# A change to a kernel

A Trainium2 kernel in raw Bass. Each change is traced through the code before it is run; then its result is given, and at the end why.

## The inputs

From the reference program:

~~~python
D_MODEL = 1024
BATCH = 1
SEQ = 256
DEPTH = 2
GRID_W = 64
CTX_LEN = 256
EPS = 1e-6
N_MOD = 6
HEAD_DIM = 64
N_Q_HEADS = 8
N_KV_HEADS = 2
Q_PER_KV = N_Q_HEADS // N_KV_HEADS
WINDOW = 128
ATTN_BLOCK = 128
BAND = 3 * ATTN_BLOCK
ROPE_BASE = 10000.0
FNET_GROUPS = 4
FNET_GROUP_DIM = 128
FNET_WIDTH = FNET_GROUPS * FNET_GROUP_DIM
HYENA_WIDTH = 512
HYENA_ORDER = 2
SHORT_CONV = 3
FILTER_EMB = 33
FILTER_BANDS = (FILTER_EMB - 1) // 2
FILTER_HIDDEN = 64
DECAY_TARGET = 1e-2
FAST_DECAY_PCT = 0.3
SLOW_DECAY_PCT = 1.5
ATTN_WIDTH = N_Q_HEADS * HEAD_DIM
KV_WIDTH = N_KV_HEADS * HEAD_DIM
N_BRANCHES = 3
Q_OFF = 0
K_OFF = Q_OFF + ATTN_WIDTH
V_OFF = K_OFF + KV_WIDTH
F_OFF = V_OFF + KV_WIDTH
H_OFF = F_OFF + FNET_WIDTH
G_OFF = H_OFF + (HYENA_ORDER + 1) * HYENA_WIDTH
IN_WIDTH = G_OFF + N_BRANCHES * D_MODEL
N_EXPERTS = 16
N_GROUPS = 4
EXPERTS_PER_GROUP = N_EXPERTS // N_GROUPS
TOP_K = 2
EXPERT_FF = 1024
EXPERT_BLOCK = 128
~~~

The reference program's inputs, by name, type and shape:

~~~text
x: float32 [1, 256, 1024]
c: float32 [1, 1024]
ctx: float32 [1, 256, 1024]
c_ctx: float32 [1024]
w_mod: float32 [2, 1024, 6144]
b_mod: float32 [2, 6144]
norm_mix: float32 [2, 1024]
norm_ffn: float32 [2, 1024]
w_in: float32 [2, 1024, 5888]
attn_sink: float32 [2, 8]
conv_w: float32 [2, 3, 1536]
conv_b: float32 [2, 1536]
filt_w1: float32 [2, 33, 64]
filt_b1: float32 [2, 64]
filt_freq: float32 [2, 64]
filt_w2: float32 [2, 64, 64]
filt_b2: float32 [2, 64]
filt_w3: float32 [2, 64, 2048]
hyena_bias: float32 [2, 2, 512]
w_branch_attn: float32 [2, 512, 1024]
w_branch_fnet: float32 [2, 512, 1024]
w_branch_hyena: float32 [2, 512, 1024]
w_out: float32 [2, 1024, 1024]
w_router: float32 [1024, 16]
b_router: float32 [16]
w_exp_gate: float32 [2, 16, 1024, 1024]
w_exp_up: float32 [2, 16, 1024, 1024]
w_exp_down: float32 [2, 16, 1024, 1024]
norm_final: float32 [1024]
~~~

## The kernel

This version passes the check below. Parts that the changes do not touch are left out, as marked.

~~~python
from contextlib import ExitStack
import numpy as np
import concourse.bass as bass
from concourse import mybir
F32 = mybir.dt.float32
F32R = mybir.dt.float32r
I32 = mybir.dt.int32
ALU = mybir.AluOpType
ACT = mybir.ActivationFunctionType
AX = mybir.AxisListType
P = 128
D = 1024
KB = D // P
SEQ = 256
DEPTH = 2
# ... lines 16 to 20 left out
HY = 512
CH = 512
# ... lines 23 to 47 left out
K_ID, K_TRI, K_ONE = 0, 128, 256
# ... lines 49 to 51 left out
K_MASK = K_ROPE + 2 * 4 * HD
K_EXP = K_MASK + 2 * 512
# ... lines 54 to 59 stand in the diff
    return [tb for tb in range(4) if tb not in tokens_of(l)]
def early_blocks(l):
# ... lines 62 to 65 left out
    T = tokens_of(l)
    out = [("row", 0), ("row", 1)] if l == 0 else [("row", 0)]
    for tb in T:
# ... lines 69 to 83 left out
def plan_jobs(l):
    T = tokens_of(l)
    S = list(range(len(T) // 2))
# ... lines 87 to 96 left out
        for tb in T:
            job("act", "in", l, c, tb)
        for tb in late_rows(l) if c == "x2" else ():
            for half in range(2):
                job("dve", "hT", l, 0, tb, half)
    for tb in T:
        job("act", "in", l, "q", tb)
    for tb in range(4):
        job("act", "in", l, "kv", tb)
    for tb in T:
        job("act", "in", l, "f", tb)
    for tb in range(4):
        job("act", "kT", l, tb)
    for tb in T:
# ... lines 111 to 136 left out
    for tb in T:
# ... lines 138 to 145 left out
    for tb in T:
        for half in range(2):
# ... lines 148 to 172 left out
GROUPS = [(l, part) for l in range(DEPTH) for part in range(3)]
# ... lines 174 to 189 left out
ADDED = {}
for _u in range(2 * KB, 6 * KB):
# ... lines 192 to 198 stand in the diff
    def by_block(a):
        return a.reshape(2, P, -1).transpose(1, 0, 2).reshape(P, -1)
# ... lines 201 to 207 left out
    half = np.pi * (np.outer(255 - 2 * p, 2 * freq + 1) % 2048) / 1024
# ... lines 209 to 213 left out
    for i, at in enumerate((t // 64, t % 64)):
# ... lines 215 to 227 left out
def hybrid_kernel(nc, A, out):
    jobs = [(("fc",), "dve")]
# ... lines 230 to 235 stand in the diff
        jobs += plan_jobs(l)
    order = [n for n, _ in jobs]
    taker = dict(jobs)
    DONE = {n: i + 1 for i, n in enumerate(order)}
    TAKEN, seen = {}, {"act": 0, "dve": 0}
    for n in order:
        seen[taker[n]] += 1
        TAKEN[n] = seen[taker[n]]
# ... lines 244 to 264 left out
        for key, _, _ in mix[n_mix:until]:
# ... lines 266 to 275 left out
    with ctx:
# ... lines 277 to 294 left out
        ones = const[:, K_ONE:K_ONE + P]
# ... lines 296 to 303 left out
        def lent(a, n):
            return ring[:, M + a:M + a + n]
        z = lent(0, 6144).rearrange("p (t c n) -> p t c n", t=4, c=3)
        hT_flat = hT[:, :, :].rearrange("p k n -> p (k n)")
        filt_pm = [[lent(at, 2048).rearrange("p (s t n) -> p s t n", s=2, t=2) for at in (at0, at1)]
                   for at0, at1 in ((0, 3072), (8192, 10240))]
        filt_abs = [[[a.rearrange("p (t n) -> p t n", t=2) for a in two] for two in layer]
                    for layer in (((lent(8704, 1024), lent(2048, 1024)), (lent(9728, 1024), lent(5120, 1024))),
                                  ((hT_flat[:, 2048:3072], hT_flat[:, 0:1024]),
                                   (hT_flat[:, 3072:4096], hT_flat[:, 1024:2048])))]
# ... lines 314 to 320 stand in the diff
        hid = [a.rearrange("p (i n) -> p i n", i=4) for a in (lent(11264, 1024), mixed[:, 2560:3584])]
        pq = lent(11264, 1024).rearrange("p (i n) -> p i n", i=2)
# ... lines 323 to 328 left out
        rnorm = [[filt_abs[0][0][0][:, 1, :], mixed[:, 2560:3072]], [filt_abs[1][0][0][:, 1, :], lent(0, 512)]]
# ... lines 330 to 333 left out
        A_bc, B_bc = scale_shift[:, :, 0, :], scale_shift[:, :, 1, :]
# ... lines 335 to 337 left out
        hrow = work[:, 6144:8192].rearrange("p (i n) -> p i n", i=2)
# ... lines 339 to 416 left out
        tok_no = sb("tok_no", [P, 4])
        most = sb("most", [P, 1], I32)
# ... lines 419 to 425 stand in the diff
        ys_dram = nc.dram_tensor("ys_dram", (P * NE, D), F32, kind="Internal").ap()
        ys_over = [nc.dram_tensor(f"ys_over{l}", (P * NE * OVER_BLOCKS[l], D), F32, kind="Internal").ap()
                   for l in range(DEPTH)]
        h2_of = [nc.dram_tensor(f"h2_dram{l}", (P * len(tokens_of(l)), D), F32, kind="Internal").ap() for l in range(DEPTH)]
        row_tok_of = [nc.dram_tensor(f"row_tok{l}", (P * ROWS_PER_PART, 1), I32, kind="Internal").ap()
# ... lines 431 to 437 left out
        unit_loaded = [sem(f"unit_loaded{i}") for i in range(KB)]
        ride_loaded = [sem(f"ride_loaded{i}") for i in range(3)]
        unit_used = sem("unit_used")
# ... lines 441 to 443 left out
        mod_made = sem("mod_made")
        mm_done = sem("mm_done")
        act_took = sem("act_took")
        dve_took = sem("dve_took")
# ... lines 448 to 452 left out
        ab_loaded = sem("ab_loaded")
        g_loaded = sem("g_loaded")
        squared = sem("squared")
# ... lines 456 to 464 left out
        spec_stored = [sem(f"spec_stored{i}") for i in range(2)]
        spec_loaded = sem("spec_loaded")
        x_loaded = sem("x_loaded")
# ... lines 468 to 478 left out
        ab_second = sem("ab_second")
# ... lines 480 to 489 left out
        conv_done = sem("conv_done")
        spec_ready = sem("spec_ready")
# ... lines 492 to 531 left out
                                                  "st", "got", "pace")} for l in range(DEPTH)]
        ctx.enter_context(nc.allow_non_contiguous_dma(reason="small vectors laid along the partitions"))
# ... lines 534 to 540 stand in the diff
            if g == 1:
                return lent(11264, CH), lent(11264 + CH, CH)
            at = 2048 if g else 4608
            return mixed[:, at:at + CH], mixed[:, at + CH:at + 2 * CH]
        def unit_at(u):
            if u < KB:
                return unit_first[u], unit_loaded[u], 16
            i = unit_buffer(u)
            return unit_ride[i], ride_loaded[i], 16 * (UNITS_IN[i].index(u) + 1)
        def unit_src(u):
            l, part = GROUPS[u // KB]
# ... lines 552 to 604 left out
        def _(sp):
# ... lines 606 to 609 left out
            def conv_weights(l, c):
                if c == 2:
                    sp.wait_ge(conv_done, 3 * T_BEFORE[l] + len(tokens_of(l)))
                w, loaded = conv_w[c % 2], convw_loaded[c % 2]
# ... lines 614 to 629 left out
            for dst, src in filter_weights(0):
                sp.dma_start(dst, src).then_inc(filt_loaded[0], 16)
            for to, w in tap_weights(0):
                sp.dma_start(to, w).then_inc(taps_loaded[0], 16)
            for u in range(KB):
                dst, loaded, _ = unit_at(u)
                sp.dma_start(dst, unit_src(u)).then_inc(loaded, 16)
                if u == 2:
                    sp.dma_start(const[:, 0:K_HY], const_rows[:, 0:K_HY]).then_inc(const_loaded, 16)
            owner[3] = (unit_used, 1)
            n = 0
            for l in range(DEPTH):
                until = layer_start[l + 1] if l + 1 < DEPTH else len(mix)
                while n < until:
# ... lines 644 to 650 left out
                    for half in range(2):
                        wait_place(2 * s + half)
                        part = slice(half * k2, (half + 1) * k2)
                        if key[0] == "b" and key[2] == 0:
                            for g in range(NKV):
                                heads = src[:, 2 * k2 * g + half * k2:2 * k2 * g + (half + 1) * k2, :]
                                sp.dma_start(dst[g * HD:(g + 1) * HD, part, :], heads).then_inc(slot_loaded[2 * s + half], 16)
                        else:
                            sp.dma_start(dst[:, part, :], src[:, part, :]).then_inc(slot_loaded[2 * s + half], 16)
# ... lines 660 to 663 left out
                    if key[0] == "in":
                        seqs = range(len(tokens_of(l)) // 2)
                        if key[2] == "x1":
                            sp.wait_ge(mm_done, DONE[("hT", l, 0, 0, 0)])
                            if l == 0:
                                sp.wait_ge(mod_stored, 64)
# ... lines 670 to 676 stand in the diff
                        elif key[2] == "x2" and not late_rows(l):
                            for s in seqs[1:]:
                                conv_rows(l, 0, s)
                            conv_weights(l, 2)
                        elif key[2] in ("q", "kv") and not late_rows(l):
# ... lines 682 to 687 left out
                def load(e, p):
                    i = position(e, p) % N_RAW
                    if isinstance(e, int) and e == 0 and p < N_RAW:
                        wait_place(i)
                        if i // 2 == 2:
                            sp.wait_ge(mm_done, DONE[("o", l, 1, tokens_of(l)[-1])])
                    else:
                        sp.wait_ge(lo_done, ready_at(e, p) + (l * PER_LAYER - N_RAW))
# ... lines 696 to 709 left out
                sp.wait_ge(dve_took, TAKEN[("tot", l)])
                busiest = sp.value_load(most[0:1, 0:1], min_val=0, max_val=512)
                with sp.If(busiest > P):
                    sp.wait_ge(w_used, (l + 1) * PER_LAYER)
                    if l + 1 == DEPTH:
                        for k in range(2):
                            sp.wait_ge(got_loaded[k], 32 * (l + 1))
# ... lines 717 to 735 left out
        def _(pool):
# ... lines 737 to 744 left out
            def bias_rows(g):
                l, part = GROUPS[g]
# ... lines 747 to 755 left out
            def store_group(g):
                l, part = GROUPS[g]
                pool.wait_ge(mod_made, g + 1)
                for j in range(4):
                    c = 4 * part + j
                    pool.dma_start(mod_dram[l, :, c // 2, (c % 2) * CH:(c % 2 + 1) * CH],
                                   group_stage(g)[0][32 * j:32 * j + 2, :]).then_inc(mod_stored, 16)
            def load_unit(u):
                dst, loaded, _ = unit_at(u)
                earlier = UNITS_IN[unit_buffer(u)]
                before = earlier[earlier.index(u) - 1] if u > earlier[0] else 0
                if before >= (KB if u < 5 * KB else 5 * KB):
                    if before < 2 * KB:
                        pool.wait_ge(unit_used, before + 1)
                    else:
                        pool.wait_ge(unit_added, ADDED[before])
                pool.dma_start(dst, unit_src(u)).then_inc(loaded, 16)
# ... lines 773 to 778 left out
            for r in (0, HALF_ROWS):
                pool.dma_start(hp_dram[:, r, :], zeros).then_inc(zero_stored, 16)
# ... lines 781 to 816 stand in the diff
                    for u in range(KB, KB + 2):
                        load_unit(u)
# ... lines 819 to 834 left out
                pool.wait_ge(y_ready, 2 * (T_BEFORE[l] + len(T)))
# ... lines 836 to 851 left out
                pool.dma_start(x[:, 0:2, :], x_src.rearrange("(t p) n -> p t n", p=P)).then_inc(x_loaded, 16)
                if len(T) > 2:
                    pool.dma_start(x[:, 2:4, :], A["ctx"][0].rearrange("(t p) n -> p t n", p=P)).then_inc(x_loaded, 16)
# ... lines 855 to 876 left out
                first_rows = row_tok_of[l][0:P * NE, :].rearrange("(p m) o -> p (m o)", p=P)
# ... lines 878 to 990 left out
        def _(act):
            took = [0]
            def take(name):
                assert taker[name] == "act" and TAKEN[name] == took[0] + 1, name
                took[0] += 1
                act.wait_ge(mm_done, DONE[name])
                return bank[(DONE[name] - 1) % N_BANK]
# ... lines 998 to 1007 left out
            def squares(ph, tbs, ready):
                for k, tb in enumerate(tbs):
                    ready(k)
                    dump = [hrow[:, i, :] for i in range(2)]
                    if k >= len(dump):
                        act.wait_ge(squared, SQUARES[ph] + k + 1 - len(dump))
                    nc.scalar.activation(dump[k % len(dump)], x[:, tb, :], ACT.Square,
                                         accum_out=stat[:, 0, k:k + 1]).then_inc(squared, 1)
            def square_of(ph, k, tb, out):
                nc.scalar.activation(out, x[:, tb, :], ACT.Square, accum_out=stat[:, 0, k:k + 1]).then_inc(squared, 1)
            def root(ph, at, nt, n=0):
                act.wait_ge(var_ready, ROOTS[ph] + n + 1)
                nc.scalar.activation(stat[:, 2, at:at + nt], stat[:, 1, at:at + nt], ACT.Sqrt).then_inc(root_ready, 1)
            def split_high(key):
                c = SPLIT_NO[key]
                s, v = slot_at[key]
                for q in range(4):
                    act.wait_ge(slot_loaded[2 * s + q // 2], v)
                    if c == 0:
                        act.wait_ge(unit_used, KB)
                    elif key[0] == "o" and key[2] == 1:
                        T = tokens_of(key[1])
                        act.wait_ge(dve_took, TAKEN[("b", key[1], 2, q // 2, T[min(2 * (q % 2) + 1, len(T) - 1)])])
                    else:
                        if q < 3:
                            act.wait_ge(split_used, 3 * (c - 1) + q + 1)
                        else:
                            act.wait_ge(mm_done, DONE[SPLIT[c - 1][1]])
                    cols, n = quarter(key, q)
                    nc.scalar.activation(high_of(key, q)[:, 0:n], ring[:, cols], ACT.Copy).then_inc(split_hi, 1)
                    yield
# ... lines 1039 to 1043 left out
            def transposed(l, tb):
                for half in range(2):
                    b = take(("hT", l, 1, tb, half))
                    nc.scalar.activation(hT[:, 4 * half:4 * half + 4, tb * P:(tb + 1) * P],
                                         b[:, :].rearrange("p (k n) -> p k n", k=4), ACT.Copy)\
                        .then_inc(act_took, 1)
            def logits(l, tb):
                b = take(("r", l, tb))
                nc.scalar.activation(rt[:, 0, tb * NE:(tb + 1) * NE], b[:, 0:NE], ACT.Copy).then_inc(act_took, 1)
# ... lines 1053 to 1059 left out
            def filter_step(l, g):
# ... lines 1061 to 1064 left out
                if g in (2, 3):
                    o = g - 2
                    for sign in (1, 0):
                        for tt in range(2):
                            act.wait_ge(dve_took, TAKEN[("f3", l, o, sign, tt)])
                            nc.scalar.activation(filt_abs[l][o][sign][:, tt, :], filt_pm[l][o][:, sign, tt, :], ACT.Abs)\
                                .then_inc(diff_abs, 1)
                if g in (5, 7):
                    o = g // 7
                    b = take(("fr", l, o))
                    nc.scalar.activation(rnorm[l][o], b[:, :], ACT.Copy).then_inc(act_took, 1)
            for kind, *what in OPENING:
# ... lines 1077 to 1087 stand in the diff
                def rows_high(tb):
                    for half in range(2):
# ... lines 1090 to 1095 stand in the diff
                    act.wait_ge(combined, T_BEFORE[l - 1] + tb + 1)
# ... lines 1097 to 1104 stand in the diff
                    for k, tb in enumerate(T):
                        if k == begin:
                            for _ in range(3):
                                next(ahead)
# ... lines 1109 to 1115 left out
                        nc.scalar.activation(hstage[:, i % 2, :], b[:, :], ACT.Copy).then_inc(act_took, 1)
                        act.wait_ge(act_took, took[0])
# ... lines 1118 to 1135 left out
                for tb in T:
                    b = take(("in", l, "q", tb))
                    if tb < 2:
                        nc.scalar.activation(qrow[:, tb, :], b[:, :], ACT.Copy).then_inc(act_took, 1)
                    else:
                        nc.scalar.activation(qrow[:, tb, :].rearrange("p (j g d) -> p g j d", g=2, j=4),
                                             b[:, :].rearrange("p (g j d) -> p g j d", g=2, j=4), ACT.Copy,
                                             scale=HD ** -0.5).then_inc(act_took, 1)
# ... lines 1144 to 1199 left out
                S = len(T) // 2
# ... lines 1201 to 1260 left out
                loaded = base_loads[l]
                Wb = l * PER_LAYER
                def high(e, p):
# ... lines 1264 to 1380 left out
        def _(dve):
            steps = [0]
            took = [0]
            def link(ins):
                steps[0] += 1
                ins.then_inc(dve_step, 1)
                dve.wait_ge(dve_step, steps[0])
            def take(name):
                assert taker[name] == "dve" and TAKEN[name] == took[0] + 1, name
                took[0] += 1
                dve.wait_ge(mm_done, DONE[name])
                return bank[(DONE[name] - 1) % N_BANK]
            def TT(o, a, b, op):
                return nc.vector.tensor_tensor(o, a, b, op)
            def modulation(g):
                part = GROUPS[g][1]
# ... lines 1397 to 1409 left out
            def add_unit(l, br, kind, q):
# ... lines 1411 to 1414 left out
                src, loaded, v = unit_at(u)
# ... lines 1416 to 1428 left out
            def hidden_layer(l, n):
# ... lines 1430 to 1436 left out
                dve.wait_ge(dve_took, took[0])
# ... lines 1438 to 1459 left out
            def tap_norm(l, o):
                b = take(("fn", l, o))
                nc.vector.reciprocal(rcol[l][:, o, :], b[:, 0:4]).then_inc(dve_took, 1)
                dve.wait_ge(dve_took, took[0])
                TT(norm_at[l][o], ident.unsqueeze(1).broadcast_to([P, 4, P]),
                   rcol[l][:, o, :].unsqueeze(2).broadcast_to([P, 4, P]), ALU.mult).then_inc(norm_spread, 1)
            def modulated(row, k, tb):
                link(nc.vector.scalar_tensor_tensor(out=row, in0=x[:, tb, :], scalar=stat[:, 3, k:k + 1],
                                                    in1=A_bc[:, tb // 2, :], op0=ALU.mult, op1=ALU.mult))
# ... lines 1469 to 1495 stand in the diff
                elif g in (2, 3):
                    for _ in taps(l, g - 2):
                        pass
                elif g in (4, 6):
                    tap_norm(l, g // 6)
                else:
                    tap_spectra(l, g // 7)
            def inverse_rms(ph, at, nt, n=0):
                cols = slice(at, at + nt)
                s0, s1, s2, s3, s4 = (stat[:, i, cols] for i in range(5))
                dve.wait_ge(squared, SQUARES[ph] + at + nt)
                nc.vector.tensor_scalar(s1, s0, 1.0 / D, EPS, ALU.mult, ALU.add).then_inc(var_ready, 1)
                dve.wait_ge(root_ready, ROOTS[ph] + n + 1)
                link(nc.vector.reciprocal(s3, s2))
                link(TT(s4, s3, s3, ALU.mult))
                link(TT(s4, s4, s1, ALU.mult))
                link(nc.vector.tensor_scalar(s4, s4, -0.5, 1.5, ALU.mult, ALU.add))
                link(TT(s3, s3, s4, ALU.mult))
            def split_low(key):
                for q in range(4):
                    dve.wait_ge(split_hi, 4 * SPLIT_NO[key] + q + 1)
# ... lines 1517 to 1529 stand in the diff
            nc.vector.tensor_copy(fcol, b[:, 0:3 * DEPTH].rearrange("p (i l) -> p l i", l=DEPTH)).then_inc(dve_took, 1)
            dve.wait_ge(dve_took, took[0])
# ... lines 1532 to 1540 stand in the diff
                    modulation(*what)
            dve.wait_ge(small_loaded, N_SMALL)
            link(nc.vector.tensor_copy(tok_no[:, :], tok_id[:, :]))
            def low_parts(l, tb, half, name, lo, in_sem, v):
                b = take(name)
                dve.wait_ge(in_sem, v)
                TT(lo[:, tb, 4 * half:4 * half + 4, :], back_to_front(b, tb),
                   hT_hi[:, 4 * half:4 * half + 4, tb * P:(tb + 1) * P].bitcast(F32), ALU.subtract).then_inc(dve_took, 1)
            def low_rows(l, tb):
                if l and tb < 2:
                    dve.wait_ge(x_stored[tb], 16)
# ... lines 1552 to 1573 stand in the diff
                for tb in late_rows(l):
                    next(low)
                    dve.wait_ge(mm_done, DONE[("hT", l, 0, tb - 2, 1)])
                    modulated(hrow[:, tb % 2, :], tb, tb)
# ... lines 1578 to 1583 left out
            def combine_last(l, k, tb):
# ... lines 1585 to 1589 left out
                dve.wait_ge(combined, T_BEFORE[l] + k + 1)
            def combine(l, k, tb):
# ... lines 1592 to 1594 left out
                dve.wait_ge(scaled, T_BEFORE[l] + k + 1)
# ... lines 1596 to 1600 left out
                dve.wait_ge(combined, T_BEFORE[l] + k + 1)
            def rotate(row, tb, nh, j):
# ... lines 1603 to 1608 left out
                TT(t0, row.rearrange("p (h d) -> p h d", h=nh), cos, ALU.mult).then_inc(dve_step, 1)
# ... lines 1610 to 1620 left out
            for l in range(DEPTH):
# ... lines 1622 to 1691 left out
                else:
# ... lines 1693 to 1702 left out
                    for c, name in ((1, "q"), (2, "kv")):
                        conv = convolve(c)
                        low = split_low(("in", l, name))
                        for k in range(nt):
                            next(low)
                            if c == 2 and k == nt - 1:
                                next(ahead)
                            next(conv)
                    turn_queries(ahead)
# ... lines 1712 to 1717 stand in the diff
                link(nc.vector.tensor_scalar(minus_sink, sink[:, l, :], -1.0, None, ALU.mult))
                def heads_of(a, j):
# ... lines 1720 to 1728 left out
                for i in range(len(pairs) + 3):
                    if i < len(pairs):
# ... lines 1731 to 1740 left out
                        dve.wait_ge(dve_took, took[0])
# ... lines 1742 to 1750 left out
                dve.wait_ge(dve_took, took[0])
# ... lines 1752 to 1754 left out
                S = nt // 2
                def weigh_spectrum(o, s):
                    for half in range(2):
# ... lines 1758 to 1764 left out
                        dve.wait_ge(dve_took, took[0])
                        ui = take(("u", l, o, s, (FI0, FI1)[half]))
                        link(TT(hy_tmp[:, 0, :], ui[:, :], im, ALU.mult))
                        TT(hy_tmp[:, 1, :], ui[:, :], re, ALU.mult).then_inc(dve_took, 1)
# ... lines 1769 to 1775 stand in the diff
                    y0, y1 = z[:, 2 * s, 0, :], z[:, 2 * s + 1, 0, :]
                    gate0, gate1 = z[:, 2 * s, 1 + o, :], z[:, 2 * s + 1, 1 + o, :]
                    dve.wait_ge(act_took, TAKEN[("c", l, o, s, 1)])
                    b = take(("c", l, o, s, 0))
                    link(TT(h0, b[:, :], odd, ALU.add))
                    TT(h1, b[:, :], odd, ALU.subtract).then_inc(dve_took, 1)
                    dve.wait_ge(dve_took, took[0])
                    if o == 0:
# ... lines 1784 to 1786 left out
                        TT(y1, h0, h1, ALU.subtract).then_inc(y_ready, 1)
# ... lines 1788 to 1790 left out
                    dve.wait_ge(y_ready, 2 * T_BEFORE[l] + 2 * (o * S + s + 1))
# ... lines 1792 to 1801 left out
                for br in range(3):
# ... lines 1803 to 1810 left out
                    TT(branch_lo[br][:, :, 0:w], branch_T[br][:, :, 0:w], branch_hi[:, :, 0:w].bitcast(F32),
                       ALU.subtract).then_inc(branch_low, 1)
# ... lines 1813 to 1820 left out
                    for n in range(2):
# ... lines 1822 to 1827 left out
                        for tb in T:
# ... lines 1829 to 1832 left out
                            dve.wait_ge(act_took, TAKEN[g])
                            gb = gate_half[n][:, tb, :]
                            m = merged[:, tb, n * CH:(n + 1) * CH]
                            if br == 0:
                                TT(m, b[:, :], gb, ALU.mult).then_inc(dve_took, 1)
                                dve.wait_ge(dve_took, took[0])
                                continue
                            TT(merge_tmp, b[:, :], gb, ALU.mult).then_inc(dve_took, 1)
                            dve.wait_ge(dve_took, took[0])
# ... lines 1842 to 1844 left out
                            else:
                                ins.then_inc(merged_ready, 1)
                                dve.wait_ge(merged_ready, 2 * T_BEFORE[l] + n * nt + T.index(tb) + 1)
# ... lines 1848 to 1858 left out
                dve.wait_ge(x_loaded, (64, 80)[l])
                for k, tb in enumerate(T):
                    for n in range(2):
                        b = take(("o", l, n, tb))
                        link(TT(out_tmp, b[:, :], G_bc[:, tb // 2, n * CH:(n + 1) * CH], ALU.mult))
                        xt = x[:, tb, n * CH:(n + 1) * CH]
                        TT(xt, xt, out_tmp, ALU.add).then_inc(dve_took, 1)
# ... lines 1866 to 1872 stand in the diff
                    return rt[:, i, 0:w16]
                def r4(i):
# ... lines 1875 to 1882 left out
                def low(e, p):
                    pos = position(e, p)
                    dve.wait_ge(hi_done, ready_at(e, p) + Wb)
                    TT(w_lo[:, pos % N_SPLIT, :], raw(pos % N_RAW), w_hi[:, pos % N_SPLIT, :].bitcast(F32),
                       ALU.subtract).then_inc(lo_done, 1)
# ... lines 1888 to 2005 left out
                def low_of(bk, hi, lo, half, par, made, out_sem, v):
                    dve.wait_ge(made, v)
                    part = slice(4 * half, 4 * half + 4)
# ... lines 2009 to 2055 left out
                dve.wait_ge(dve_took, TAKEN[("tot", l)])
# ... lines 2057 to 2071 left out
                if l + 1 < DEPTH:
# ... lines 2073 to 2076 left out
                    for _ in made:
                        pass
                    filter_step(l + 1, 3)
                    filter_step(l + 1, 4)
                    for k in range(2):
                        combine(l, k, T[k])
# ... lines 2083 to 2089 stand in the diff
                    for k, tb in enumerate(T):
                        add_last(l, k, tb)
# ... lines 2092 to 2099 left out
        def _(pe):
            at = [0]
            def begin(*name):
                i = at[0]
                assert order[i] == name, (order[i], name)
                if i >= N_BANK:
                    old = order[i - N_BANK]
                    pe.wait_ge(act_took if taker[old] == "act" else dve_took, TAKEN[old])
                at[0] += 1
                return bank[i % N_BANK]
            def mm(o, a, b, first, last):
                return nc.tensor.matmul(o, a, b, start=first, stop=last)
# ... lines 2112 to 2119 left out
            def modulation():
# ... lines 2121 to 2123 left out
                src, loaded, v = unit_at(u)
                if u == 0:
                    pe.wait_ge(c_ready, 1)
                if k == 0 and g:
                    pe.wait_ge(mod_made, g)
# ... lines 2129 to 2161 left out
            def tap_spectra(l, o):
                for k, (blk, sign) in enumerate(((FR0, 0), (FR1, 0), (FI0, 1), (FI1, 1))):
                    if k == spread_at(l):
                        pe.wait_ge(norm_spread, 2 * l + o + 1)
                        b = begin("fr", l, o)
                        mm(b[:, :], ones, norm_at[l][o].rearrange("p j n -> p (j n)"), True, True).then_inc(mm_done, 1)
                    b = begin("fk", l, o, k)
                    if l in FOLDED:
                        mm(b[:, :], dft[:, k % 2, (FR0, FI0)[k // 2], :], filt_pm[l][o][:, k // 2, k % 2, :], True, True)\
                            .then_inc(mm_done, 1)
                        continue
                    for tt in range(2):
                        ins = mm(b[:, :], dft[:, tt, blk, :], filt_pm[l][o][:, sign, tt, :], tt == 0, tt == 1)
                    ins.then_inc(mm_done, 1)
            def filter_step(l, g):
                if g == 0:
# ... lines 2178 to 2181 left out
                    mm(b[0:64, 0:SEQ], w1[l], feats[l], True, True).then_inc(mm_done, 1)
                elif g == 1:
# ... lines 2184 to 2187 left out
                    mm(b[:, 0:SEQ], w2[l], hid[l][0:64, 2, :], True, True).then_inc(mm_done, 1)
# ... lines 2189 to 2194 left out
                else:
                    tap_spectra(l, g // 7)
            pe.wait_ge(fcol_loaded, 16 * 7)
            b = begin("fc")
            mm(b[:, 0:3 * DEPTH], frows.rearrange("p h n -> p (h n)"), frow_id, True, True).then_inc(mm_done, 1)
            for kind, *what in OPENING:
                if kind == "unit":
# ... lines 2202 to 2207 stand in the diff
                nt = len(T)
                Lb = NE * l
# ... lines 2210 to 2213 left out
                def turn_row(p, k, tb, row):
                    for half in range(2):
# ... lines 2216 to 2219 left out
                        turn(b, row[:, half * 512:(half + 1) * 512], 4).then_inc(mm_done, 1)
# ... lines 2221 to 2313 left out
                for i in range(len(pairs) + 3):
# ... lines 2315 to 2330 left out
                    if i >= 3:
                        tb, j = pairs[i - 3]
                        kb = range(4) if tb < 2 else range(2, 4)
                        pe.wait_ge(act_took, TAKEN[("pt", l, tb, j, 1)])
# ... lines 2335 to 2342 left out
                pe.wait_ge(conv_done, 3 * (T_BEFORE[l] + nt))
                def spectrum(o, s):
                    for blk in (FR0, FI0, FR1, FI1):
                        b = begin("u", l, o, s, blk)
                        if o and blk == FR0:
                            if nt == 2:
                                keep_busy(b, 8)
                            pe.wait_ge(y_ready, 2 * T_BEFORE[l] + 2 * s + 1)
                        if o and blk == FI0:
                            pe.wait_ge(y_ready, 2 * T_BEFORE[l] + 2 * (s + 1))
                        mm(b[:, :], to_freq[:, blk, :], z[:, 2 * s + blk // 2, 0, :], True, True).then_inc(mm_done, 1)
                def halves(o, s):
# ... lines 2355 to 2361 stand in the diff
                        ins.then_inc(mm_done, 1)
                def first_gate(tb):
                    b = begin("g", l, 0, 0, tb)
# ... lines 2365 to 2374 left out
                def turn_y(tb, b):
                    pe.wait_ge(y_ready, 2 * T_BEFORE[l] + nt + T.index(tb) + 1)
# ... lines 2377 to 2620 left out
    for half, pos in ((0, t // 64), (1, t % 64)):
# ... lines 2622 to 2670 left out
~~~

## The check

Each version is built for the chip and then run in the instruction-level simulator with its race detector on. The run must end, and the outputs must be finite and agree with the reference within bounds. A version can fail by a data race, a semaphore race, a deadlock, NaN or inf, wrong values, a read of memory that it has not written, or a refusal by the build. The simulator fills memory that was never written with NaN and refuses most reads of bytes that still belong to an earlier tile. The race detector takes semaphore waits and drains, with what follows from them, as order. Queue order serves between TensorE's matmuls and transposes, except in the row-tile case below; on another engine it does not order a compute instruction's write after an earlier compute instruction's read, whatever the distance. It also counts as data races, when nothing orders them, two engines on one PSUM bank and 32-partition quadrant, reads included; two matmuls from different row tiles of one tiling mode into one bank and quadrant; and two Pool instructions in which different Q7 cores both read or both write the same 16 partitions, the cores being counted from each operand's start partition. A wait on an engine's compute instruction covers its earlier compute instructions. Most reads of SBUF or PSUM bytes last written under another tensor's name are refused, padding included.

## Change 1, to the kernel above

~~~diff
--- before.py
+++ after.py
@@ -54,6 +54,7 @@
 K_END = K_EXP + 64
 FR0, FR1, FI0, FI1 = range(4)
 FOLDED = (0,)
+FOLDS = 4
 def tokens_of(l):
     return [0, 1, 2, 3] if l < DEPTH - 1 else [0, 1]
 def late_rows(l):
@@ -192,7 +193,7 @@
     ADDED[_u] = ADDED.get(_u - 1, 0) + VECTORS[_u // KB]
 OPENING = [("filter", 0, 0), ("filter", 0, 1), ("unit", 0), ("filter", 0, 2), ("unit", 1), ("unit", 2), ("filter", 0, 3),
            ("unit", 3), ("unit", 4), ("filter", 0, 4), ("unit", 5), ("filter", 0, 6), ("unit", 6), ("unit", 7),
-           ("group", 0), ("filter", 0, 5), ("filter", 0, 7)]
+           ("group", 0), ("filter", 0, 5), ("spread",), ("filter", 0, 7)]
 def mirrored_constants():
     p, t, f = np.arange(P), np.arange(SEQ), np.arange(SEQ)
     held = np.concatenate([t[:P], t[:P - 1:-1]])
@@ -230,6 +231,8 @@
     for kind, *what in OPENING:
         if kind == "filter":
             jobs += [(n, filter_taker(n)) for n in filter_jobs(*what)]
+        elif kind == "spread":
+            jobs += [(("bc", j), "act") for j in range(4)]
     for l in range(DEPTH):
         for g in range(FILTER_STEPS if l else 0):
             jobs += [(n, filter_taker(n)) for n in filter_jobs(l, g)]
@@ -314,7 +317,7 @@
         merged = lent(0, 4096).rearrange("p (t n) -> p t n", t=4)
         spectra = lent(6144, 4096).rearrange("p (o b n) -> p o b n", o=2, b=4)
         made_spectra = [spectra, mixed[:, 0:4096].rearrange("p (o b n) -> p o b n", o=2, b=4)]
-        hstages = [lent(at, 1024).rearrange("p (i n) -> p i n", i=2) for at in (6144, 4096)]
+        hstages = [lent(at, 1024).rearrange("p (i n) -> p i n", i=2) for at in (10240, 4096)]
         gate_half = [lent(at, 2048).rearrange("p (t n) -> p t n", t=4) for at in (10240, 8192)]
         merge_tmp = lent(7168, 512)
         out_tmp = lent(7680, 512)
@@ -419,7 +422,7 @@
         pace = fcol[:, 0, 0:2]
         idx_beyond = c_raw[:, 0, :].rearrange("p (i t) -> p i t", i=2).bitcast(I32)
         const_rows, four_rows = (nc.inline_tensor(a, name=n).ap() for n, a in mirrored_constants().items())
-        spec_dram = nc.dram_tensor("spec_dram", (DEPTH, P, 2 * 4 * HY), F32, kind="Internal").ap()
+        spec_dram = nc.dram_tensor("spec_dram", (P, 2 * 4 * HY), F32, kind="Internal").ap()
         x_dram = nc.dram_tensor("x_dram", (P * 2, D), F32, kind="Internal").ap()
         mod_dram = nc.dram_tensor("mod_dram", (DEPTH, 2, 6, D), F32, kind="Internal").ap()
         hp_dram = nc.dram_tensor("hp_dram", (DEPTH * 2, 2 * HALF_ROWS, 3 * HY), F32, kind="Internal").ap()
@@ -534,7 +537,7 @@
         block = ctx.enter_context(nc.Block())
         T_BEFORE = [0, 4]
         SQUARES = [0, 4, 8, 12, 14]
-        ROOTS = [0, 1, 5, 7, 9]
+        ROOTS = [0, 2, 6, 8, 10]
         ROWS_AT = {(0, 0): 0, (0, 1): 4, (1, 0): 8, (1, 1): 12}
         N_SMALL = 16 * 4
         def group_stage(g):
@@ -670,7 +673,7 @@
                                 sp.wait_ge(zero_stored, 64)
                             conv_weights(l, 0)
                             for o in range(2):
-                                sp.wait_ge(spec_stored[o], 16 * (l + 1))
+                                sp.wait_ge(spec_stored[o], 16)
                             conv_weights(l, 1)
                             if not late_rows(l):
                                 conv_rows(l, 0, 0)
@@ -781,36 +784,39 @@
             for l in range(DEPTH):
                 pool.dma_start(row_tok_of[l].rearrange("(p m) o -> p (m o)", p=P), zero_i).then_inc(zero_stored, 16)
             pool.wait_ge(zero_stored, 16 * 4)
+            pool.wait_ge(unit_loaded[5], 16)
+            pool.dma_start(x[:, 0:2, :], A["x"][0].rearrange("(t p) n -> p t n", p=P)).then_inc(x_loaded, 16)
             pool.wait_ge(unit_loaded[6], 16)
-            pool.dma_start(x[:, 0:2, :], A["x"][0].rearrange("(t p) n -> p t n", p=P)).then_inc(x_loaded, 16)
             pool.dma_start(x[:, 2:4, :], A["ctx"][0].rearrange("(t p) n -> p t n", p=P)).then_inc(x_loaded, 16)
             store_group(0)
             pool.wait_ge(mod_stored, 64)
-            for seq, loaded in ((0, ab_loaded), (1, ab_second)):
-                pool.dma_start(A_bc[:, seq, :], mod_dram[0, seq, 1, :].partition_broadcast(P)).then_inc(loaded, 16)
-                pool.dma_start(B_bc[:, seq, :], mod_dram[0, seq, 0, :].partition_broadcast(P)).then_inc(loaded, 16)
+            pool.dma_start(A_bc[:, 1, :], mod_dram[0, 1, 1, :].partition_broadcast(P)).then_inc(ab_second, 16)
+            pool.dma_start(B_bc[:, 1, :], mod_dram[0, 1, 0, :].partition_broadcast(P)).then_inc(ab_second, 16)
             def add_bias(l):
-                pool.wait_ge(spec_loaded, 16 * (l + 1))
+                if l in FOLDED:
+                    pool.wait_ge(spec_ready, FOLDS)
+                else:
+                    pool.wait_ge(spec_loaded, 16)
                 for o in range(2):
                     bias = A["hyena_bias"][l, o].partition_broadcast(P).unsqueeze(1).broadcast_to([P, 2, HY])
                     pool.dma_start(spectra[:, o, 0:2, :], bias, accum_op=ALU.add).then_inc(bias_added, 16)
             def store_spectra(l):
                 for o in range(2):
                     pool.wait_ge(dve_took, TAKEN[("fk", l, o, 3)])
-                    pool.dma_start(spec_dram[l, :, o * 4 * HY:(o + 1) * 4 * HY],
+                    pool.dma_start(spec_dram[:, o * 4 * HY:(o + 1) * 4 * HY],
                                    made_spectra[l][:, o, :, :].rearrange("p b n -> p (b n)")).then_inc(spec_stored[o], 16)
             pool.dma_start(const[:, K_HY:], const_rows[:, K_HY:]).then_inc(const_rest, 16)
-            store_spectra(0)
             for l in range(DEPTH):
                 T = tokens_of(l)
                 Lb = NE * l
                 pool.wait_ge(mm_done, DONE[("hT", l, 0, 3, 1)])
                 pool.dma_start(four_d[:, 0:2 * P], A["k_four"][:, 1024:1280]).then_inc(four_loaded, 16)
                 pool.dma_start(four, four_rows).then_inc(four_loaded, 16)
-                pool.wait_ge(conv_done, 3 * (T_BEFORE[l] + len(T)))
-                for o in range(2):
-                    pool.wait_ge(spec_stored[o], 16 * (l + 1))
-                pool.dma_start(spectra.rearrange("p o b n -> p (o b n)"), spec_dram[l]).then_inc(spec_loaded, 16)
+                if l not in FOLDED:
+                    pool.wait_ge(conv_done, 3 * (T_BEFORE[l] + len(T)))
+                    for o in range(2):
+                        pool.wait_ge(spec_stored[o], 16)
+                    pool.dma_start(spectra.rearrange("p o b n -> p (o b n)"), spec_dram).then_inc(spec_loaded, 16)
                 g1 = UNITS_BEFORE[l + 2] // KB
                 pool.wait_ge(mm_done, DONE[("qT", l, T[-1])])
                 if l == 0:
@@ -1077,11 +1083,22 @@
                 if kind == "filter":
                     filter_step(*what)
                     if what == [0, 5]:
-                        squares(0, range(4), lambda k: act.wait_ge(x_loaded, 32))
-                        root(0, 0, 4)
+                        squares(0, range(2), lambda k: act.wait_ge(x_loaded, 16))
                     if what == [0, 7]:
-                        for _ in split_high(("in", 0, "v")):
-                            pass
+                        high = split_high(("in", 0, "v"))
+                        for _ in range(2):
+                            next(high)
+                        act.wait_ge(unit_used, KB)
+                        act.wait_ge(x_loaded, 32)
+                        for tb in (2, 3):
+                            square_of(0, tb, tb, hT_flat[:, tb * D:(tb + 1) * D])
+                        root(0, 2, 2, 1)
+                elif kind == "spread":
+                    for j in range(4):
+                        b = take(("bc", j))
+                        to = (B_bc, A_bc)[j // 2][:, 0, (j % 2) * CH:(j % 2 + 1) * CH]
+                        nc.scalar.activation(to, b[:, :], ACT.Copy).then_inc(act_took, 1)
+                    root(0, 0, 2)
             for l in range(DEPTH):
                 T = tokens_of(l)
                 Lb = NE * l
@@ -1090,6 +1107,9 @@
                         high_parts(l, tb, half, ("hT", l, 0, tb, half), hT_high)
                 for tb in T:
                     rows_high(tb)
+                    if (l, tb) == (0, 0):
+                        for _ in high:
+                            pass
                 if late_rows(l):
                     weigh(l - 1, late_rows(l), GOT_LATE[l - 1])
                 def late_square(tb):
@@ -1097,8 +1117,6 @@
                     square_of(2 * l, tb, tb, got_a[:, tb, :])
                 hstage = hstages[l]
                 i = 3 * T_BEFORE[l]
-                if l == 0:
-                    act.wait_ge(spec_stored[0], 16)
                 for c, name in enumerate(("v", "x1", "x2")):
                     ahead = split_high(("in", l, ("x1", "x2", "q")[c]))
                     begin, end = (len(T) - 1, len(T)) if c == 0 else (0, len(T) // 2)
@@ -1469,27 +1487,20 @@
                 TT(row, row, B_bc[:, tb // 2, :], ALU.add).then_inc(rows_ready, 1)
             def tap_spectra(l, o, beside=()):
                 dve.wait_ge(act_took, TAKEN[("fr", l, o)])
-                odd = (lent(11264, HY), lent(HY, HY))[l]
-                for part in range(2) if l in FOLDED else ():
-                    low, high = (made_spectra[l][:, o, 2 * part + i, :] for i in range(2))
-                    b = take(("fk", l, o, 2 * part))
-                    TT(low, b[:, :], rnorm[l][o], ALU.mult).then_inc(dve_took, 1)
-                    dve.wait_ge(dve_took, took[0])
-                    for _ in beside:
-                        break
-                    b = take(("fk", l, o, 2 * part + 1))
-                    link(TT(odd, b[:, :], rnorm[l][o], ALU.mult))
-                    link(TT(high, odd if part else low, low if part else odd, ALU.subtract))
-                    TT(low, low, odd, ALU.add).then_inc(dve_took, 1)
-                    dve.wait_ge(dve_took, took[0])
-                    for _ in beside:
-                        break
-                for k in () if l in FOLDED else range(4):
+                for k in range(4):
                     b = take(("fk", l, o, k))
                     TT(made_spectra[l][:, o, k, :], b[:, :], rnorm[l][o], ALU.mult).then_inc(dve_took, 1)
                     dve.wait_ge(dve_took, took[0])
                     for _ in beside:
                         break
+            def fold_spectra(l):
+                for o in range(2):
+                    for part in range(2):
+                        low, high = (made_spectra[l][:, o, 2 * part + i, :] for i in range(2))
+                        a, b = (high, low) if part else (low, high)
+                        link(TT(high, a, b, ALU.subtract))
+                        nc.vector.scalar_tensor_tensor(out=low, in0=low, scalar=2.0, in1=high, op0=ALU.mult,
+                                                       op1=ALU.add if part else ALU.subtract).then_inc(spec_ready, 1)
             def filter_step(l, g):
                 if g < 2:
                     hidden_layer(l, g)
@@ -1517,13 +1528,6 @@
                     cols, n = quarter(key, q)
                     TT(m_lo[:, cols], ring[:, cols], high_of(key, q)[:, 0:n].bitcast(F32), ALU.subtract).then_inc(split_lo, 1)
                     yield
-            def first_rows(low):
-                next(low)
-                dve.wait_ge(ab_loaded, 32)
-                for tb in range(2):
-                    modulated(hrow[:, tb, :], tb, tb)
-                    yield
-                    yield
             link(nc.vector.memset(side[0:64, :], 1.0))
             link(nc.vector.memset(side[64:P, :], -1.0))
             b = take(("fc",))
@@ -1532,9 +1536,12 @@
             for kind, *what in OPENING:
                 if kind == "filter":
                     if what == [0, 7]:
-                        inverse_rms(0, 0, 4)
+                        inverse_rms(0, 0, 2)
+                        dve.wait_ge(act_took, TAKEN[("bc", 3)])
+                        modulated(hrow[:, 0, :], 0, 0)
                         low = split_low(("in", 0, "v"))
-                        tap_spectra(0, 1, first_rows(low))
+                        next(low)
+                        tap_spectra(0, 1)
                     else:
                         filter_step(*what)
                 elif kind == "group":
@@ -1552,22 +1559,25 @@
                 for half in range(2):
                     low_parts(l, tb, half, ("hT", l, 0, tb, half), hT_lo, hT_high, 8 * l + 2 * tb + half + 1)
             def first_norm(l, low=()):
-                ph = 2 * l
-                dve.wait_ge(ab_loaded, 32 * (ph + 1))
                 T = tokens_of(l)
                 for tb in T:
                     if tb >= 2:
                         dve.wait_ge(mm_done, DONE[("hT", l, 0, tb - 2, 1)])
-                    if l == 0 and tb == 2:
+                    if (l, tb) == (0, 1):
+                        modulated(hrow[:, 1, :], 1, 1)
+                        low_rows(0, 0)
+                        next(low)
+                        next(low)
+                        inverse_rms(0, 2, 2, 1)
                         dve.wait_ge(ab_second, 32)
-                    if l and tb:
-                        low_rows(l, tb - 1)
-                    if tb >= 2 or l and tb:
+                    elif l == 0 and tb:
                         modulated(hrow[:, tb % 2, :], tb, tb)
-                    if l == 0 and tb:
-                        low_rows(l, tb - 1)
                         for _ in low:
                             pass
+                        low_rows(l, tb - 1)
+                    elif tb:
+                        low_rows(l, tb - 1)
+                        modulated(hrow[:, tb % 2, :], tb, tb)
                 low_rows(l, T[-1])
             def late_norm(l, low):
                 inverse_rms(2 * l, 2, 2, 1)
@@ -1712,6 +1722,8 @@
                     turn_keys()
                 for _ in split_low(("g", l, 0, 0)):
                     pass
+                if l in FOLDED:
+                    fold_spectra(l)
                 pairs = head_pairs(l)
                 pb = NH // NKV * T_BEFORE[l]
                 dve.wait_ge(mm_done, DONE[("fy", l, nt // 2 - 1, 3)])
@@ -1769,7 +1781,7 @@
                         dve.wait_ge(dve_took, took[0])
                         link(TT(yr, yr, hy_tmp[:, 0, :], ALU.subtract))
                         TT(yi, yi, hy_tmp[:, 1, :], ALU.add).then_inc(spec_ready, 1)
-                        dve.wait_ge(spec_ready, 2 * (o * S + s) + half + 1 + 2 * T_BEFORE[l])
+                        dve.wait_ge(spec_ready, FOLDS + 2 * (o * S + s) + half + 1 + 2 * T_BEFORE[l])
                 def unfold(o, s):
                     odd = odd_half[:, (o * S + s) % 2, :]
                     h0, h1 = hy_tmp[:, 0, :], hy_tmp[:, 1, :]
@@ -1866,7 +1878,7 @@
                         dve.wait_ge(dve_took, took[0])
                     inverse_rms(2 * l + 1, k, 1, k)
                     if k == 0:
-                        dve.wait_ge(ab_loaded, 32 * (2 * l + 2))
+                        dve.wait_ge(ab_loaded, 32 * (2 * l + 1))
                     modulated(h2row[k], k, tb)
                 w16 = nt * NE
                 def r(i):
@@ -2083,7 +2095,7 @@
                     filter_step(l + 1, 5)
                     filter_step(l + 1, 6)
                     inverse_rms(2 * (l + 1), 0, 2)
-                    dve.wait_ge(ab_loaded, 32 * (2 * (l + 1) + 1))
+                    dve.wait_ge(ab_loaded, 32 * 2 * (l + 1))
                     modulated(hrow[:, 0, :], 0, 0)
                     filter_step(l + 1, 7)
                 else:
@@ -2202,6 +2214,12 @@
                     modulation()
                 elif kind == "filter":
                     filter_step(*what)
+                elif kind == "spread":
+                    pe.wait_ge(mod_made, 1)
+                    for j in range(4):
+                        b = begin("bc", j)
+                        row = slice(32 * j, 32 * j + 1)
+                        mm(b[:, :], ones[row, :], group_stage(0)[0][row, :], True, True).then_inc(mm_done, 1)
             pe.wait_ge(small_loaded, N_SMALL)
             for l in range(DEPTH):
                 T = tokens_of(l)
@@ -2355,7 +2373,7 @@
                     for odd in (1, 0):
                         b = begin("c", l, o, s, odd)
                         if odd:
-                            pe.wait_ge(spec_ready, 2 * T_BEFORE[l] + 2 * (o * (nt // 2) + s + 1))
+                            pe.wait_ge(spec_ready, FOLDS + 2 * T_BEFORE[l] + 2 * (o * (nt // 2) + s + 1))
                         for half in range(2):
                             k = 2 * odd + half
                             ins = mm(b[:, :], from_freq[:, k, :], Yspec[:, s, k, :], half == 0, half == 1)
~~~

### Trace

Step 1. Inventory, in diff order.
- `FOLDS = 4`. OPENING gains `("spread",)` between filters 5 and 7. Four jobs `("bc", j)` are taken by ACT.
- `hstages[0]` moves from 6144 to 10240. `spec_dram` loses its layer axis.
- `ROOTS` becomes `[0, 2, 6, 8, 10]`. SP waits `spec_stored[o]` at 16.
- Pool: the x rows 0:2 DMA moves behind `unit_loaded[5]`, and rows 2:4 stay behind `unit_loaded[6]`. The seq 0 loads of A_bc and B_bc go. `add_bias` waits `spec_ready` for layer 0. `store_spectra(0)` and the layer 0 reload go.
- ACT: squares cover two blocks on `x_loaded` 16. Blocks 2 and 3 are squared on 32 into `hT_flat`. `split_high` is broken up, "spread" copies four banks, and the `spec_stored[0]` wait goes.
- DVE: `tap_spectra` no longer folds, and `fold_spectra` is added. `first_rows` goes, `first_norm` is reordered, and `spec_ready` and `ab_loaded` thresholds shift.
- PE: four K=1 matmuls for "spread", and `spec_ready` shifted.

Step 2. Job order. `jobs` gets fc, the filters, `bc` 0 to 3 after filter 5, then filter 7. PE runs OPENING in that order. ACT takes `fr` of o=0, then `bc` 0..3, then `fr` of o=1. The TAKEN numbers agree, and `begin` waits for the taker of each bank's old job. No mismatch.

Step 3. Are the broadcast matmuls legal and right? `ones[row, :]` is [1,128] and `group_stage(0)[0][row, :]` is [1,512], both from partition 32j, so the row tiles are 0, 32, 64, 96. Each output is one full bank. Four row tiles write four different banks, so no two share a bank and quadrant. `store_group` puts c = j at modulation c//2: j = 0, 1 is the shift, j = 2, 3 the scale. The copy goes to `(B_bc, A_bc)[j // 2]`, columns `(j % 2) * CH`, with row 32j being sequence 0. Values and places match. `pe.wait_ge(mod_made, 1)` orders the stage write before the read. The dtype of `ones` is in a left-out line.

Step 4. Root counters. ACT's `root(0, 0, 2)` waits `var_ready` 1. DVE's `inverse_rms(0, 0, 2)` needs `squared` 2, raises `var_ready`, then waits `root_ready` 1. The second pair is `root(0, 2, 2, 1)` with `var_ready` 2, against `inverse_rms(0, 2, 2, 1)` with `squared` 4 and `root_ready` 2. The next phase starts at ROOTS[1] = 2. These close.

Step 5. Could the split generators deadlock? ACT does two quarters before its second root. DVE takes one quarter before filter 7 and two in `first_norm` at tb 1. The third needs split_hi 3, which ACT gives after `rows_high(0)`. That needs the hT jobs for row 0, made from `hrow[:, 0, :]`, which DVE wrote earlier. DVE then raises `var_ready` 2 in `inverse_rms(0, 2, 2, 1)`, but ACT's `root(0, 2, 2, 1)` stands before `rows_high(0)`.

Step 6. That last line needs following. ACT in [0, 7] runs two highs, two squares, then `root`, which waits `var_ready >= ROOTS[0] + 1 + 1 = 2`. DVE reaches the raise only after `low_rows(0, 0)` and the third split_lo. `low_parts` waits `hT_high`, which ACT raises in `rows_high(0)`, located after the root. So ACT waits for DVE's second `var_ready`, and DVE waits for ACT's `hT_high`. Does any earlier DVE line raise `var_ready` a second time? In the opening only `inverse_rms(0, 0, 2)` does, giving 1. In `first_norm`, the order at (0,1) is `modulated`, `low_rows(0, 0)`, `next(low)`, `next(low)`, then `inverse_rms(0, 2, 2, 1)`.
`low_rows(0, 0)` calls `low_parts(..., hT_high, 2 * tb + half + 1)`, so `dve.wait_ge(hT_high, 1)`. The ACT function named in `high_parts(l, tb, half, ...)` is the only printed maker of the high half, called from `rows_high(tb)` in the layer loop. Its increment line is left out, but DVE subtracts `hT_hi`, which that call writes. Independently of it, `next(low)` for quarter q = 2 waits `split_hi >= 3`. ACT had made two quarters; the third comes from `for _ in high` after `rows_high(0)`, also behind the root. The cycle therefore stands on printed lines alone.

Step 7. Check the quarter count: DVE `next(low)` in OPENING waits split_hi 1 (`SPLIT_NO` is 0, as c == 0 marks the first key). The first `next(low)` in `first_norm` waits 2 and the second waits 3. ACT's pre-root count is 2. `root` begins `act.wait_ge(var_ready, ROOTS[ph] + n + 1)` with n = 1, hence 2. Nothing printed lets ACT past it. The hang is certain on every schedule, unless `var_ready` were raised elsewhere; `inverse_rms` is the printed incrementer.

Step 8. `x_loaded`. Pool issues rows 0:2, waits `unit_loaded[6]`, and issues rows 2:4 on the same semaphore. SP loads the units with no wait on ACT. ACT's `act.wait_ge(x_loaded, 16)` can thus be met by parts of both DMAs. The Trainium skill's DMA page says two DMAs in flight on one semaphore can satisfy an intermediate threshold before the first has landed. Formerly the only early wait was 32. This is a semaphore race, and the wait stands earlier in ACT's stream than the root.

Step 9. The fold. Part 0: high = E - O, low = 2E - high = E + O. Part 1: high = O - E, low = 2E + high = E + O. Both equal the old forms. `spec_ready` gets 4 plus 8 in layer 0, and the shifted thresholds agree. `hstages[0]` at 10240..11264 clears the spectra at 6144..10240.

Step 10. Ranking. Two faults stand: the unordered pair on `x_loaded`, met in the opening, and the cycle through `var_ready` 2, `hT_high` and `split_hi` 3. The cycle stops every run and does not depend on how DMA increments are modelled. The race comes earlier in the stream but needs the detector to treat the two Pool DMAs as unordered at the 16 wait. The certain stop ranks first: a deadlock is forecast, with the semaphore race as the main alternative.

Verdict before the run: it deadlocks (chance of passing: 5 in 100).

### Result

The version failed with a semaphore race.

~~~text
SemaphoreRace: Activation (I-1498) waits for semaphore $152 x_loaded >= 16, which can be met by Pool (I-766) (incremented it to 16) and also by Pool (I-768) (incremented it to 32): on hardware the wait may pass after either.
~~~

## Trying a fix

Step 8 found this: Activation's wait (I-1498) for x_loaded >= 16 can be met by Pool I-766 (rows 0:2, to 16) or I-768 (rows 2:4, to 32). Pool must await 16 before issuing I-768. Step 6's separate var_ready cycle is mended by raising it before low_rows(0, 0).

~~~diff
--- before.py
+++ after.py
@@ -788,4 +788,5 @@
             pool.dma_start(x[:, 0:2, :], A["x"][0].rearrange("(t p) n -> p t n", p=P)).then_inc(x_loaded, 16)
             pool.wait_ge(unit_loaded[6], 16)
+            pool.wait_ge(x_loaded, 16)
             pool.dma_start(x[:, 2:4, :], A["ctx"][0].rearrange("(t p) n -> p t n", p=P)).then_inc(x_loaded, 16)
             store_group(0)
@@ -1566,8 +1567,8 @@
                     if (l, tb) == (0, 1):
                         modulated(hrow[:, 1, :], 1, 1)
+                        inverse_rms(0, 2, 2, 1)
                         low_rows(0, 0)
                         next(low)
                         next(low)
-                        inverse_rms(0, 2, 2, 1)
                         dve.wait_ge(ab_second, 32)
                     elif l == 0 and tb:
~~~

The second x load now starts after the first has counted to 16, so its increment is ordered after the counted one. VectorE raises var_ready to 2 before it needs hT_high, which lets ScalarE pass its second root and make the high halves. No count changes. The remaining risk is an unordered reuse of mixed, hT or the spectra range whose waits lie in left-out lines; passing is somewhat likelier than not. Chance of passing: 57 in 100.

The patched version deadlocked.

~~~text
DeadlockException: Deadlock detected!
simulate(): machine quiescent with 44 timeline(s) still parked — deadlock:
  core 0 I-1583: parked on SemWait { wait: SyncWait { sync_type: semaphore, id: 100, ant_name: Some("slot_loaded0"), wait_mode: sem_ge_imm, wait_value: Some(32), wait_reg: None }, receive_overhead_ns: 4 }
  core 0 I-3696: parked on SemWait { wait: SyncWait { sync_type: semaphore, id: 177, ant_name: Some("stage_loaded0"), wait_mode: sem_ge_imm, wait_value: Some(48), wait_reg: None }, receive_overhead_ns: 7 }
  core 0 I-3698: parked on DeviceAcquire { device: Engine { engine: DVE, component: WAIT_STAGE }, role: OTHER, parts: DeviceParts { mask: 65535, mode: 0 } }
  core 0 I-3700: parked on DeviceAcquire { device: Engine { engine: DVE, component: WAIT_STAGE }, role: OTHER, parts: DeviceParts { mask: 65535, mode: 0 } }
[cut]
~~~

### A second try, on top of the first

The race is gone, so the run got past it and another fault of the change shows. Two waits printed as parked want slot_loaded0 at 32 and stage_loaded0 at 48; the list is cut and names no SP line. slot_loaded comes from SP, and stage_loaded0 likely from its conv_rows. In key "x1" of layer 0, SP waits for spec_stored[o] at 16, ahead of conv_weights(l, 1) and every later load. The change deleted store_spectra(0), the only layer 0 raiser. The layer 1 store needs work behind those loads, so the cycle closes. The old wait also proved that DVE had finished the spectra and rnorm[0][1] in mixed; where conv_w[1] lies is in a left-out line. Layer 0 therefore gets the condition under which the store was issued, dve_took at TAKEN of fk 3; layer 1 keeps its store.

~~~diff
--- before.py
+++ after.py
@@ -674,5 +674,8 @@
                             conv_weights(l, 0)
                             for o in range(2):
-                                sp.wait_ge(spec_stored[o], 16)
+                                if l in FOLDED:
+                                    sp.wait_ge(dve_took, TAKEN[("fk", l, o, 3)])
+                                else:
+                                    sp.wait_ge(spec_stored[o], 16)
                             conv_weights(l, 1)
                             if not late_rows(l):
~~~

DVE takes the layer 0 fk jobs in the opening, with no need of SP's later loads, so SP goes on to the conv weights, the rows and slot 0. Layer 1 is unchanged, and no count moves. The remaining risk is in later code not yet run: Pool's add_bias now waits for fold_spectra, and the spectra stay in the ring, where a left-out buffer may overlap them. Chance of passing: 66 in 100.

The patched version passed the check.

The run confirms that the three hunks together pass the simulator; the patched version was not run on a chip. The race is cured and SP proceeds. The `dve_took` waits rest on a guess at left-out buffers and likely add more order than needed. The `inverse_rms` move was not tested alone. "Pool must await 16" is too strong: a semaphore per x DMA would also do. Given up is the overlap of those DMAs.

## Why change 1 failed

Increments that a wait did not count must be ordered after it or after those it counted. The message applies this; the Trainium skill's DMA page gives the reason: every engine of a DMA posts its own +1. Before the change the first wait took the full total. A chip could square stale rows of x; that harm was not run.

Second rule: a wait needs an increment reachable without passing it. `store_spectra(0)` supplied one before.

The trace in hindsight. Step 8 found the race and step 10 ranked it wrongly. Step 10 said that the race "needs the detector to treat the two Pool DMAs as unordered", though no printed wait on `x_loaded` stands between them and step 8 had already cited the rule. Step 8 also noted that ACT's wait for 16 comes before the root, so every run meets the race before the cycle.

The cycle of steps 6 and 7 stands on the printed lines, though no run stopped at it. The patched version removes it: `inverse_rms(0, 2, 2, 1)` now stands before `low_rows(0, 0)`, so `var_ready` reaches 2 before DVE needs `hT_high`.

No step tested SP's `sp.wait_ge(spec_stored[o], 16)`, though step 1 lists both that wait and the removal of `store_spectra(0)`. The second run hung, and the run with only that wait changed passed.

To carry over. When a change adds a wait for part of a semaphore's total, check that every increment it does not count is ordered after that wait or after the increments it counts, or give each DMA a semaphore of its own. When a store is removed, look for every wait that its increment served.
